# A change to a kernel

A Trainium2 kernel in raw Bass. Each change is traced through the code before it is run; then its result is given, and at the end why.

## The inputs

From the reference program:

~~~python
D_MODEL = 1024
BATCH = 1
SEQ = 256
DEPTH = 1
N_MEM = 256
SSD_EXPAND = 2
D_INNER = SSD_EXPAND * D_MODEL
SSD_HEAD_DIM = 64
SSD_HEADS = D_INNER // SSD_HEAD_DIM
SSD_GROUPS = 4
SSD_STATE = 128
CONV_WIDTH = 4
SSD_CHUNK = 128
XBC_DIM = D_INNER + 2 * SSD_GROUPS * SSD_STATE
MLA_HEADS = 16
QK_NOPE_DIM = 64
QK_ROPE_DIM = 32
QK_HEAD_DIM = QK_NOPE_DIM + QK_ROPE_DIM
V_HEAD_DIM = 64
Q_LORA_RANK = 384
KV_LORA_RANK = 256
ROPE_THETA = 10000.0
Q_BLOCK = 128
XA_HEADS = 4
XA_HEAD_DIM = D_MODEL // XA_HEADS
N_EXPERT_GROUPS = 4
EXPERTS_PER_GROUP = 8
N_EXPERTS = N_EXPERT_GROUPS * EXPERTS_PER_GROUP
TOP_K = 2
D_EXPERT = 256
RMS_EPS = 1e-6
IN_SPLITS = (D_INNER, XBC_DIM, SSD_HEADS, Q_LORA_RANK, KV_LORA_RANK, QK_ROPE_DIM, D_MODEL, D_MODEL)
IN_PROJ_DIM = D_INNER + XBC_DIM + SSD_HEADS + Q_LORA_RANK + KV_LORA_RANK + QK_ROPE_DIM + 2 * D_MODEL
PLE_DIM = 256
MIX_WIDTH = D_MODEL
HG_WIDTH = D_MODEL // 2
HG_HEADS = 4
HG_DK = HG_WIDTH // HG_HEADS
HG_CHUNK = 64
def setup_inputs(seed=0):
    out = dict(first_inputs(seed))
    for name, value in second_inputs(seed + 1).items():
        if name != "x":
            out[name + "_2"] = value
    return out
def setup_inputs(seed=0):
    import zlib
    import numpy as np
    out = dict(_drawn_inputs(seed))
    spreads = {}
    factors = {'ssd_norm': 3.183,
     'q_a_norm': 8.0,
     'kv_a_norm': 4.364,
     'norm_xattn': 5.792,
     'norm_mem': 3.575,
     'b_router_group': 22.523,
     'b_router_expert': 25.839,
     'hg_out_norm_2': 2.814,
     'norm_moe': 6.75,
     'sb_out_norm_2': 2.807}
    for name, (base, spread) in spreads.items():
        noise = np.random.default_rng([zlib.crc32(name.encode()), seed]).standard_normal(out[name].shape)
        drawn = base * np.exp(spread * noise) if base else spread * noise
        out[name] = jnp.asarray(drawn.astype(out[name].dtype))
    for name, factor in factors.items():
        out[name] = (out[name] * factor).astype(out[name].dtype)
    return out
~~~

## The kernel

This version passes the check below. Parts that the changes do not touch are left out, as marked.

~~~python
import itertools
import numpy as np
import concourse.bass as bass
from concourse import mybir
F32 = mybir.dt.float32
F32R = mybir.dt.float32r
I32 = mybir.dt.int32
U8 = mybir.dt.uint8
ALU = mybir.AluOpType
ACT = mybir.ActivationFunctionType
AX = mybir.AxisListType
KB = 1024
# ... lines 13 to 18 left out
class Marks:
# ... lines 20 to 25 left out
    def did(self, name, *label, by=1):
        self.count[name] = self.count.get(name, 0) + by
        if label:
            self.value[label] = name, self.count[name]
        return self.sem(name), by
# ... lines 31 to 35 left out
    def now(self, name):
        return self.sem(name), self.count.get(name, 0)
# ... lines 38 to 40 left out
    def wait_ge(self, sem, n):
        if sem is None:
            assert isinstance(self.e, Idle), n
            return
        key = sem.name
        if self.done.get(key, 0) < n:
            self.done[key] = n
            self.e.wait_ge(sem, n)
# ... lines 49 to 62 left out
class Banks:
# ... lines 64 to 68 left out
    def take(self, *use, among=(0, 1, 2, 3, 4, 5, 6, 7)):
        i = self.turn.get(among, 0)
        self.turn[among] = i + 1
        b = among[i % len(among)]
        n = self.uses.get(b, 0)
        self.uses[b] = n + 1
        self.of[use] = b
        self.marks.value["emptied", *use] = f"{self.name}{b}", n + 1
        return self.tiles[b], (self.marks.sem(f"{self.name}{b}"), n)
    def ps(self, *use):
        return self.tiles[self.of[use]]
    def emptied(self, *use):
        return self.marks.did(f"{self.name}{self.of[use]}")
def constants():
    p = np.arange(128)
    ident = np.eye(128, dtype=np.float32)
    qk = np.where(p[None, :] <= p[:, None], 0.0, NEG).astype(np.float32)
    sl = np.where(p[None, :] >= p[:, None], 0.0, NEG).astype(np.float32)
    st = np.where(p[None, :] > p[:, None], 0.0, NEG).astype(np.float32)
    tri = (p[:, None] >= p[None, :]).astype(np.float32)
    perm = np.zeros((128, 128), np.float32)
# ... lines 90 to 94 left out
    inv = (np.float32(10000.0) ** (-(np.arange(16, dtype=np.float32)) / np.float32(16))).astype(np.float32)
    extra = np.zeros((128, 128), np.float32)
    extra[:, 0] = inv[p % 16]
    extra[:, 1] = np.where(p % 32 < 16, -1.0, 1.0)
    extra[:, 8:40] = np.arange(32, dtype=np.float32)[None, :]
    extra[:, 40:72] = 32 - np.arange(32, dtype=np.float32)[None, :]
    cst = np.concatenate([ident, qk, sl, st, tri, perm, extra], axis=1)
    masks = np.zeros((128, 7, 128), np.float32)
    for i in range(7):
        L = 2 << i
# ... lines 105 to 112 stand in the diff
           "ffn_post_norm_2", "hg_lower_gamma_2")
def turned(a):
    return a.T.reshape(-1, 128, a.shape[0]).transpose(1, 0, 2).reshape(128, -1)
def columns(a):
    return a.reshape(-1, 128).T
def ffn_order():
    order = [(name, c) for c in range(2) for name in ("gate", "up")]
    for c in range(11):
        order += [("gate", c + 2), ("down", c), ("up", c + 2)] if c < 9 else [("down", c)]
    return order
def weights(I):
# ... lines 124 to 131 left out
    add("dt", np.tile(w_in[:, 5120:5152], 4), slice(None))
# ... lines 133 to 135 left out
    add("ck", np.concatenate([w_in[:, 5664:5792], np.tile(w_in[:, 5792:5824], 4)], axis=1), slice(None))
# ... lines 137 to 139 left out
    for q in range(4):
        w = I["w_q_b"][0][:, 384 * q:384 * q + 384].reshape(3, 128, 4, 96).transpose(1, 0, 2, 3)
        nope, rope, swap = w[..., :64], w[..., 64:], np.concatenate([w[..., 80:], w[..., 64:80]], axis=-1)
        heads = [np.concatenate([rope, swap, nope] if h % 2 else [nope, rope, swap], axis=-1)[:, :, h] for h in range(4)]
        parts.append(("q_b", 3, np.stack(heads, axis=2).reshape(128, -1)))
# ... lines 145 to 174 left out
def build(nc, I, out, parts, vectors):
    at = [(nc.sbuf_base + 63) // 64 * 64]
    def sb(name, shape, dt, offset=None):
        n = 1 if dt == U8 else 4
        for s in shape[1:]:
            n *= s
        if offset is None:
            offset = at[0]
            at[0] += (n + 63) // 64 * 64
        return nc.alloc_sbuf_tensor_at(name, shape, dt, offset=offset)
# ... lines 185 to 190 left out
    xu_at = at[0]
    XUh, XUl = sb("XUh", [128, 8, 256], F32R), sb("XUl", [128, 8, 256], F32R)
    H = sb("H", [128, 8, 256], F32)
# ... lines 194 to 217 left out
    psum = [nc.alloc_psum_tensor(f"ps{i}", [128, 512], F32) for i in range(8)]
    marks = Marks(nc)
    did, at_, now = marks.did, marks.at, marks.now
    bank, sbank, dbank, tbank, ebank = (Banks(marks, psum, n) for n in ("bank", "sbank", "dbank", "tbank", "ebank"))
# ... lines 222 to 234 left out
    expert = {(n, e): i for n in ("gate", "up", "down") for e, i in enumerate(place["e_" + n])}
# ... lines 236 to 272 left out
    def plain_of(i):
        return raw_of(i).rearrange("p (a b) -> p a b", a=pieces[i][1])
# ... lines 275 to 279 left out
    final_pre = vec[:, nvec:nvec + 8]
# ... lines 281 to 306 left out
    memT = sb("memT", [128, 8, 256], F32, xu_at)
# ... lines 308 to 317 left out
    ohs, sel = R("ohs", [128, 2, 2, 32], F32, 19 * KB), R("sel", [128, 2, 32], F32, 19 * KB + 512)
    pgrp, comb = sb("pgrp", [128, 8, 2, 2], F32, sm_at), sb("comb", [128, 2, 128], F32, cs_at)
    combT, posrow = sb("combT", [128, 256], F32, cs_at + KB), R("posrow", [128, 2, 256], F32, 74 * KB)
    slots, wsl = R("slots", [128, 144], F32, 72 * KB), R("wsl", [128, 16], F32, 72 * KB + 576)
    strict = R("strict", [128, 128], F32, 74 * KB)
    eq = [R("speq0", [128, 256], F32, 72 * KB + 640), sb("speq1", [128, 128], F32, cst_at + 5 * 512)]
# ... lines 324 to 329 stand in the diff
    T8d = sb("T8d", [128, 8, 256], F32, xu_at)
    dhs = [sb(f"moehs{j}", [128, 2, 256], F32, xu_at + (8 + 2 * j) * KB) for j in range(4)]
    reset, masks = R("reset", [128, 1024], F32, 70 * KB), sb("masks", [128, 896], U8, rbase + 75 * KB)
    hq, hz = R("hq", [128, 4, 256], F32, 0), R("hz", [128, 4, 256], F32, 4 * KB)
    hv, hg = R("hv", [128, 2, 512], F32, 8 * KB), R("hg", [128, 4, 256], F32, 12 * KB)
    sq, sk = R("sq", [128, 4, 256], F32, 16 * KB), R("sk", [128, 4, 256], F32, 20 * KB)
# ... lines 336 to 341 left out
    XP, r1 = R("XP", [128, 8, 256], F32, 0), R("r1", [128, 256], F32, 74 * KB)
# ... lines 343 to 367 left out
    def halves(ps, a=2):
        return ps[:, :].rearrange("p (a n) -> p a n", a=a)
# ... lines 370 to 372 left out
    def pe_program(pe):
        w = Once(pe)
        def triple(ps, h, l, xh, xl, kt, ready=None, start=True, stop=True, loose=False):
# ... lines 376 to 385 left out
        def chunk(name, c, xh, xl, kt, ready, nt=2, banks=bank, among=(0, 1, 2, 3, 4, 5, 6, 7), between=None, lead=False):
# ... lines 387 to 400 left out
            t.then_inc(*did("w_used", "used", i))
        def chunks_late(name, cs, xh, xl, kt, ready, late, between=None, lead=False):
            pss = {}
            for part in (range(late), range(late, kt)):
                for c in cs:
# ... lines 406 to 421 left out
                    if kt - 1 in part:
                        t.then_inc(*did("w_used", "used", i))
                    elif c == cs[0] and between is not None:
                        between()
        def chunk_tok(name, c, xh, xl, kt, ready, banks=bank):
# ... lines 427 to 436 left out
            t.then_inc(*did("w_used", "used", i))
# ... lines 438 to 446 left out
        def chunk_plain(i, x, ready, *use, among=(0, 1, 2, 3, 4, 5, 6, 7), ks=(0, 1, 2, 3, 4, 5, 6, 7), banks=ebank,
# ... lines 448 to 453 left out
            w.wait_ge(*at_("loaded", i))
# ... lines 455 to 460 left out
            t.then_inc(*did("w_used", "used", i))
# ... lines 462 to 469 left out
        def slim(i, ps):
            wt = plain_of(i)
            w.wait_ge(*at_("loaded", i))
# ... lines 473 to 475 left out
            t.then_inc(*did("w_used", "used", i))
        ps, free = bank.take("dt")
        slim(first["dt"], ps[:, 0:256])
        ps, free = bank.take("n_mix", "ms")
# ... lines 480 to 483 left out
        ps, free = bank.take("dtk")
# ... lines 485 to 733 left out
        ps, free = bank.take("n_moe", "ms")
# ... lines 735 to 748 left out
        ps, free = bank.take("rank")
# ... lines 750 to 755 left out
        ps, free = bank.take("count")
# ... lines 757 to 766 left out
        joined = marks.count["w_used"]
# ... lines 768 to 786 left out
        ps, free = ebank.take("rcol")
# ... lines 788 to 900 left out
        ps, free = ebank.take("n_post1", "ms")
# ... lines 902 to 908 left out
        ps, free = ebank.take("ffn", "gate", 0, among=(0, 1, 2, 3))
# ... lines 910 to 940 left out
        ps, free = ebank.take("n_ffn", "ms", among=(0, 1, 2, 3))
# ... lines 942 to 964 left out
        ps, free = ebank.take("n_post2", "ms", among=(4, 5, 6, 7))
# ... lines 966 to 984 left out
    def pe_dense(pe, w):
        for use in routed:
            w.wait_ge(*at_("emptied", *use))
        ps, free = dbank.take("dcombT", among=(0, 1, 2, 3))
# ... lines 989 to 993 left out
        ps, free = dbank.take("rrow", among=(0, 1, 2, 3))
# ... lines 995 to 1003 left out
        def up(n, e):
# ... lines 1005 to 1014 left out
            else:
                t.then_inc(*did("w_used", "used", i))
        def down(e):
            i = expert["down", e]
            x = plain_of(i)
            w.wait_ge(*at_("loaded", i))
# ... lines 1021 to 1026 left out
            if e < 28:
                t.then_inc(*did("w_used", "used", i))
# ... lines 1029 to 1041 left out
    def pe_sparse(pe, w):
        for use in routed:
            w.wait_ge(*at_("emptied", *use))
        def gather(g):
            for q in range(2):
# ... lines 1047 to 1050 left out
                for j in range(2):
                    w.wait_ge(*at_("moe", "pg", g, j))
# ... lines 1053 to 1056 left out
                t.then_inc(*did("moe_pe", "gx", g, q))
# ... lines 1058 to 1066 left out
        def turn_positions():
# ... lines 1068 to 1071 left out
            t.then_inc(*did("moe_pe", "moe", "combT"))
        def spread_positions():
            ps, free = sbank.take("posrow", among=(5,))
            w.wait_ge(*free)
            w.wait_ge(*at_("moe", "combT_out"))
            for k in range(2):
                t = pe.matmul(ps[:, 256 * k:256 * k + 256], ident[0:64, 32 + k:33 + k].broadcast_to([64, 128]), combT[0:64, :])
            t.then_inc(*did("moe_pe", "moe", "posrow"))
        def up(g, between=None):
            ps, free = sbank.take("up", g, among=(0, 1))
            w.wait_ge(*free)
            for n, name in enumerate(("gate", "up") if g < 7 else ("gate",)):
                if n and between is not None:
                    between()
                for e in range(4 * g, 4 * g + 4):
                    w.wait_ge(*at_("loaded", expert[name, e]))
                for k in range(8):
                    w.wait_ge(*at_("emptied", "gx", g, k // 4))
                    for e in range(4):
# ... lines 1091 to 1093 left out
                        if k == 7:
                            t.then_inc(*did("w_used", "used", expert[name, 4 * g + e]))
# ... lines 1096 to 1102 left out
        def down(g):
            dps = []
# ... lines 1105 to 1109 left out
            for e in range(4 * g, 4 * g + 4):
                w.wait_ge(*at_("loaded", expert["down", e]))
            for f in range(2):
                for k in range(2):
                    for e in range(4):
# ... lines 1115 to 1117 left out
                        if f == k == 1:
                            t.then_inc(*did("w_used", "used", i))
        def scatter(g):
            for _, free in yb:
                w.wait_ge(*free)
            w.wait_ge(*at_("moe", "pt", g))
            w.wait_ge(*at_("emptied", "down", g, 0))
            w.wait_ge(*at_("emptied", "down", g, 1))
            for d in range(8):
                ps = yb[d // 2][0][:, 256 * (d % 2):256 * (d % 2) + 256]
                c = slice(128 * d, 128 * d + 128)
                t = pe.matmul(ps, Y[:, c], PT[:, :], start=g == 0 and d % 2 == 0, stop=False, skip_group_check=True)
# ... lines 1130 to 1134 left out
        for g in range(7):
            up(g, between=first_tables if g == 0 else None)
            if g == 0:
                spread_positions()
                yb = [sbank.take("sy", j, among=(4 + j,)) for j in range(4)]
# ... lines 1140 to 1143 left out
            down(g)
        scatter(6)
        up(7)
    def pe_last(pe, w):
        for e in range(28, 32):
            w.wait_ge(*at_("loaded", expert["up", e]))
        for k in range(8):
            for e in range(4):
                o = 32 * e
                t = pe.matmul(psum[0][o:o + 32, 256:512], Xg[:, k, o:o + 32], plain_of(expert["up", 28 + e])[:, k, :],
                              start=k == 0, stop=k == 7)
                if k == 7:
                    t.then_inc(*did("w_used", "used", expert["up", 28 + e]))
        w.wait_ge(*at_("last", "act"))
        w.wait_ge(*at_("last", "shs"))
        ps, free = tbank.take("turn", among=(0,))
# ... lines 1160 to 1186 stand in the diff
        def table(name):
            if state["table"] != name:
                state["table"] = name
                act.preload_act_table_set(name)
        def copy(out, in_, **kw):
            return act.activation(out, in_, ACT.Copy, **kw)
        def ahead(last, stop):
            while state["split"] <= last and state["split"] < stop:
# ... lines 1195 to 1198 left out
                w.wait_ge(*at_("loaded", i))
# ... lines 1200 to 1204 left out
                copy(h[:, 0:n], r).then_inc(*did("w_hi", "hi", i))
        def upcoming(name, c, stop=moe0):
            ahead(first[name] + c + 2, stop)
        def norm(nm, src, nt, D, gain, src_at, free_at, ng=1, hs=None, banks=bank):
# ... lines 1209 to 1213 left out
            act.activation(T8[:, 0:m, :], src[:, 0:m, :], ACT.Square).then_inc(*did("norm_act", nm, "sq" if n % 2 == 0 else "squares"))
            w.wait_ge(*at_("dma", "const"))
            for k in range(k1, n):
                t = copy(T8b[:, k, :], src[:, k, :], scale=gain[:, k:k + 1])
            if k1 < n:
                t.then_inc(*did("norm_act", nm, "gain"))
# ... lines 1220 to 1223 left out
            act.activation(r, ps[:, 0:256 * ng], ACT.Ln, scale=1.0 / D, bias=epsc).then_inc(*banks.emptied(nm, "ms"))
            w.wait_ge(*at_("emptied", nm, "ms"))
            act.activation(r, r, ACT.Exp, scale=-0.5).then_inc(*did("norm_act", nm, "r"))
            yield
            if hs is not None:
                for i, (k0, k1) in enumerate(cuts):
                    w.wait_ge(*at_(nm, "dst", i))
                    copy(hs[:, k0:k1, :], T8b[:, k0:k1, :]).then_inc(*did("norm_act", nm, "hi", i))
# ... lines 1232 to 1234 left out
        def square(nm, dst, src, c):
            act.activation(dst[:, 2 * c:2 * c + 2, :], src, ACT.Square).then_inc(*did("norm_act", nm, "sq", c))
        def root(nm, r, banks, D=1024):
            table(LOGEXP)
            w.wait_ge(*at_(nm, "ms"))
            act.activation(r, banks.ps(nm, "ms")[:, 0:256], ACT.Ln, scale=1.0 / D, bias=epsc).then_inc(*banks.emptied(nm, "ms"))
            w.wait_ge(*at_("emptied", nm, "ms"))
            act.activation(r, r, ACT.Exp, scale=-0.5).then_inc(*did("norm_act", nm, "r"))
        def gained(nm, src, gain, c):
            for k in (2 * c, 2 * c + 1):
                copy(XP[:, k, :], src[:, k, :], scale=gain[:, k:k + 1]).then_inc(*did("norm_act", nm, "x", k))
        def upper_x(nm, c):
            f = slice(2 * c, 2 * c + 2)
            w.wait_ge(*at_(nm, "x", 2 * c + 1))
            copy(XUh[:, f, :], XP[:, f, :]).then_inc(*did("norm_act", nm, "hi", c))
        def evac(dst, *use, func=ACT.Copy, banks=bank):
            w.wait_ge(*at_("used", first[use[0]] + use[1]))
            act.activation(dst, halves(banks.ps(*use)), func).then_inc(*banks.emptied(*use))
# ... lines 1253 to 1261 left out
        for c in range(4):
            w.wait_ge(*at_("n_mix", "dst", c))
            copy(XUh[:, 2 * c:2 * c + 2, :], T8b[:, 2 * c:2 * c + 2, :]).then_inc(*did("norm_act", "n_mix", "hi", c))
# ... lines 1265 to 1268 left out
        w.wait_ge(*now("dt_act"))
        act.activation(s2, s2, ACT.Exp, scale=-1.0).then_inc(*did("dt_act"))
        w.wait_ge(*now("dt_act"))
        act.activation(s3, s2, ACT.Ln, scale=1.0, bias=1.0).then_inc(*did("dt_act", "dt", "ln"))
# ... lines 1273 to 1286 left out
        for name, c0, n in (("bc", 16, 4), ("xs", 0, 8)):
            for c in range(n):
# ... lines 1289 to 1291 left out
                for j in range(2):
# ... lines 1293 to 1295 left out
                    if turn > 4:
                        w.wait_ge(*now("conv_act"))
                    act.activation(x, bank.ps(name, c)[:, 256 * j:256 * j + 256], ACT.Identity,
                                   scale=cw[:, 72 + f:73 + f], bias=cb[:, f:f + 1]).then_inc(*did("conv_act", "conv", "tap3", f))
# ... lines 1300 to 1306 left out
        copy(kpe[:, :], bank.ps("ck", 0)[:, 256:512]).then_inc(*bank.emptied("ck", 0))
        def ssd():
            yield
            for g in range(4):
# ... lines 1311 to 1323 left out
                act.activation(M[:, 1, :, :], M[:, 1, :, :], ACT.Exp, scale=-1.0).then_inc(*did("ssd_act", "ssd", "e", g, 1))
# ... lines 1325 to 1394 left out
        for q in range(2):
            upcoming("kv_b", q)
            for r in range(2):
# ... lines 1398 to 1403 left out
                copy(kn[1][64:128, a:a + 2, :], ps[64:128, :, :]).then_inc(*bank.emptied("kn", q, r))
            for j in range(2):
                w.wait_ge(*(at_("v", q, 0) if j == 0 else at_("used", first["kv_b"] + q)))
                copy(V[:, j, 512 * q:512 * q + 512], bank.ps("v", q, j)[:, :]).then_inc(*bank.emptied("v", q, j))
# ... lines 1408 to 1416 left out
        def turned_p(g):
# ... lines 1418 to 1420 left out
            for j in range(2):
                copy(PT0[:, 2 * j:2 * j + 2, :], halves(bank.ps("pT", g, j))).then_inc(*bank.emptied("pT", g, j))
            copy(PT1[:, :, :], halves(bank.ps("pT", g, 2), 4)).then_inc(*bank.emptied("pT", g, 2))
        def values(g):
            w.wait_ge(*at_("o", g))
            copy(OAh[:, 2 * g:2 * g + 2, :], halves(bank.ps("o", g))).then_inc(*did("mla_act", "mla", "oh", g))
# ... lines 1427 to 1448 left out
        def mix_upper(c):
            w.wait_ge(*at_("mix", "sum", c))
            copy(MXh[:, 2 * c:2 * c + 2, :], G[:, 2 * c:2 * c + 2, :]).then_inc(*did("mix_act", "mix", "hi", c))
# ... lines 1452 to 1484 left out
        for c in range(4):
            upcoming("xv", c)
            w.wait_ge(*at_("used", first["xv"] + c))
            copy(v2[:, :, 256 * c:256 * c + 256], halves(bank.ps("xv", c))).then_inc(*bank.emptied("xv", c))
            if c == 2:
                for mj in range(2):
                    for r in range(2):
                        w.wait_ge(*at_("xa_pT", mj, r))
                        copy(PXT[mj][:, 2 * r:2 * r + 2, :], halves(bank.ps("xpT", mj, r))).then_inc(*bank.emptied("xpT", mj, r))
        for hd in range(4):
            w.wait_ge(*at_("xa_o", hd))
            copy(OXh[:, 2 * hd:2 * hd + 2, :], halves(bank.ps("xo_h", hd))).then_inc(*did("xa_act", "xa", "oh", hd))
        for c in range(4):
# ... lines 1498 to 1501 left out
            if c < 3:
                for k in (2 * c, 2 * c + 1):
                    t = copy(T8b[:, k, :], H[:, k, :], scale=col["norm_moe"][:, k:k + 1])
                t.then_inc(*did("norm_act", "n_moe", "x", c))
# ... lines 1506 to 1508 left out
        act.activation(rmoe, sums, ACT.Ln, scale=1.0 / 1024, bias=epsc).then_inc(*bank.emptied("n_moe", "ms"))
        w.wait_ge(*at_("emptied", "n_moe", "ms"))
        act.activation(rmoe, rmoe, ACT.Exp, scale=-0.5).then_inc(*did("norm_act", "n_moe", "r"))
        w.wait_ge(*at_("n_moe", "r"))
        for q in range(2):
            for j in range(2):
                w.wait_ge(*at_("xtok", j, q))
                copy(XT[:, j, 512 * q:512 * q + 512], bank.ps("xtok", j, q)[:, :], scale=rmoe[:, j:j + 1]).then_inc(*bank.emptied("xtok", j, q))
# ... lines 1517 to 1527 left out
        joined = marks.count["last_act"]
        marks.count["last_act"] = counted.get("last_act", 0)
        state["table"] = None
        with act.If(most <= CAP):
            act_sparse(act, w, copy, table)
        assert marks.count["last_act"] == joined
# ... lines 1534 to 1548 stand in the diff
        gf = col["norm_final"]
        for c in range(4):
            for k in (2 * c, 2 * c + 1):
                t = act.activation(sqb[:, k, :], H[:, k, :], ACT.Square, scale=gf[:, k:k + 1])
            t.then_inc(*did("norm_act", "n_pre2", "sq", c))
        ahead(first["hq"] + 1, end)
        w.wait_ge(*at_("n_pre2", "ms"))
        ps = ebank.ps("n_pre2", "ms")
        act.activation(rs[:, 256:512], ps[:, 0:256], ACT.Ln, scale=1.0 / 1024, bias=epsc).then_inc(*did("norm_act"))
        w.wait_ge(*now("norm_act"))
        act.activation(ru[:, :], rs[:, 256:512], ACT.Exp, scale=-1.0).then_inc(*did("norm_act", "n_final", "r_2"))
        act.activation(r1[:, :], rs[:, 256:512], ACT.Exp, scale=-0.5).then_inc(*did("norm_act", "n_final", "r"))
        w.wait_ge(*at_("n_pre2", "mean"))
        act.activation(rs[:, 0:256], ru[:, :], ACT.Ln, bias=epsc).then_inc(*did("norm_act"))
        w.wait_ge(*now("norm_act"))
        act.activation(rs[:, 0:256], rs[:, 0:256], ACT.Exp, scale=-0.5).then_inc(*did("norm_act", "n_pre2", "r2"))
        ahead(first["sq"], end)
        def chain(t):
            t.then_inc(*did("hg_act"))
            w.wait_ge(*now("hg_act"))
# ... lines 1569 to 1571 left out
        chain(act.activation(he1[:, :, :], he1[:, :, :], ACT.Exp, scale=-1.0))
        act.activation(he1[:, :, :], he1[:, :, :], ACT.Ln, bias=1.0, scale=1.0).then_inc(*did("hg_act", "hg", "soft"))
# ... lines 1574 to 1576 left out
        chain(act.activation(he1[:, :, :], he1[:, :, :], ACT.Exp, scale=-1.0))
        act.activation(he1[:, :, :], he1[:, :, :], ACT.Ln, bias=1.0, scale=1.0).then_inc(*did("hg_act", "hg", "logf"))
# ... lines 1579 to 1595 left out
        def soft_z(g):
# ... lines 1597 to 1599 left out
            w.wait_ge(*now("sb_act"))
            act.activation(Sp, Sp, ACT.Exp, scale=-1.0).then_inc(*did("sb_act"))
            w.wait_ge(*now("sb_act"))
            act.activation(Sp, Sp, ACT.Ln, bias=1.0, scale=1.0).then_inc(*did("sb_act", "sb", "ln", g))
        def stick_a(g):
            w.wait_ge(*at_("emptied", "srem", 4 * g + 3))
            act.activation(Zs[g], Zs[g], ACT.Exp).then_inc(*did("sb_act", "sb", "a", g))
# ... lines 1607 to 1637 left out
        for nm, x, k0 in (("n_sb", "osb", 4), ("n_hg", "oh", 0)):
            for q in range(2):
                k = k0 + 2 * q
                w.wait_ge(*at_(x, q))
                act.activation(T8[:, k:k + 2, :], halves(ebank.ps(x, q)), ACT.Square).then_inc(*did("norm_act", nm, "squares"))
# ... lines 1643 to 1648 left out
        def upper_mix(i):
            w.wait_ge(*at_("mi", "x", 2 * i))
            w.wait_ge(*at_("mi", "x", 2 * i + 1))
            copy(MIh[:, 4 * i:4 * i + 4, :], T8b[:, 4 * i:4 * i + 4, :]).then_inc(*did("mi_act", "mi", "hi", i))
# ... lines 1653 to 1678 left out
        copy(PTh[:, :, :], pT[:, :, :]).then_inc(*did("ffn_act", "pt", "hi"))
# ... lines 1680 to 1683 left out
        def up_act(c):
            w.wait_ge(*at_("emptied", "ffn", "up", c))
            if c > 1:
                w.wait_ge(*at_("used", ffn["down", c - 2]))
            copy(fah[c % 2][:, :, :], fhs[c % 2][:, :, :]).then_inc(*did("ffn_act", "ffn", "hi", c))
# ... lines 1689 to 1733 left out
                copy(Xg[:, 4 * q:4 * q + 4, :], halves(sbank.ps("gx", g, q), 4)).then_inc(*sbank.emptied("gx", g, q))
# ... lines 1735 to 1757 left out
                copy(posrow[:, :, :], halves(sbank.ps("posrow"))).then_inc(*sbank.emptied("posrow"))
# ... lines 1759 to 1766 left out
            copy(Y[:, 0:512], sbank.ps("down", g, 0)[:, :]).then_inc(*sbank.emptied("down", g, 0))
    def dve_program(dve):
# ... lines 1769 to 2170 left out
        def residual(name, c):
            w.wait_ge(*at_("used", first[name] + c))
            dve.tensor_tensor(H[:, 2 * c:2 * c + 2, :], H[:, 2 * c:2 * c + 2, :], halves(bank.ps(name, c)), ALU.add).then_inc(*bank.emptied(name, c))
# ... lines 2174 to 2193 left out
        for j in range(2):
            sj = sm[:, 32 * j:32 * j + 32]
            w.wait_ge(*at_("xa_sc", j))
            for r in range(2):
                dve.tensor_scalar(Px[j][:, 2 * r:2 * r + 2, :], halves(bank.ps("xsc", j, r)), 1.0 / 16, None, ALU.mult).then_inc(*bank.emptied("xsc", j, r))
# ... lines 2199 to 2208 left out
        for hd in range(4):
            w.wait_ge(*at_("xa", "oh", hd))
            rest(OXl[:, 2 * hd:2 * hd + 2, :], halves(bank.ps("xo_h", hd)), OXh[:, 2 * hd:2 * hd + 2, :]).then_inc(*bank.emptied("xo_h", hd))
# ... lines 2212 to 2230 left out
        def r_(t):
            t.then_inc(*did("route_dve"))
            w.wait_ge(*now("route_dve"))
# ... lines 2234 to 2267 left out
        ps = bank.ps("rank")
# ... lines 2269 to 2278 left out
        for j in range(2):
            dve.tensor_scalar(eq[j][:, 0:128], iota128, comb[:, j, 32:33], None, ALU.is_equal).then_inc(*did("route_dve", "eq", j))
        for j in range(2):
            w.wait_ge(*at_("eq", j))
            dve.scalar_tensor_tensor(out=Pg[:, j, :], in0=iota128, scalar=comb[:, j, 33:34], in1=eq[j][:, 0:128],
                                     op0=ALU.is_equal, op1=ALU.add).then_inc(*did("route_dve", "moe", "pg", 0, j))
# ... lines 2285 to 2298 left out
            dve_dense(dve, w)
        w.done = dict(held_)
        joined = marks.count["last_dve"]
        marks.count["last_dve"] = counted.get("last_dve", 0)
        with dve.If(most <= CAP):
# ... lines 2304 to 2315 stand in the diff
        for c in range(4):
# ... lines 2317 to 2324 stand in the diff
        w.wait_ge(*now("norm_dve"))
        dve.tensor_tensor(T8[:, 0:2, :], T8[:, 0:2, :], T8[:, 2:4, :], ALU.add).then_inc(*did("norm_dve", "n_final", "acc"))
        ahead(first["hq"], end)
        add_squares("n_pre2", sqb)
        ahead(first["hq"] + 1, end)
        lA = lb[:, 24:28].unsqueeze(2).broadcast_to([128, 4, 256])
        diag = [SC0[:, :, 0:128], SC1[:, :, :]]
        w.wait_ge(*at_("n_pre2", "ms"))
        w.wait_ge(*at_("n_final", "r_2"))
        dve.scalar_tensor_tensor(out=ru[:, :], in0=ebank.ps("n_pre2", "ms")[:, 256:512], scalar=1.0 / 1024, in1=ru[:, :],
                                 op0=ALU.mult, op1=ALU.mult).then_inc(*ebank.emptied("n_pre2", "ms"))
        marks.value["n_pre2", "mean"] = marks.value["emptied", "n_pre2", "ms"]
        w.wait_ge(*at_("n_final", "r"))
        w.wait_ge(*at_("n_pre2", "r2"))
        dve.tensor_tensor(ru[:, :], r1[:, :], rs[:, 0:256], ALU.mult).then_inc(*did("norm_dve", "n_pre2", "r"))
        w.wait_ge(*at_("n_pre2", "r"))
# ... lines 2341 to 2365 left out
        w.wait_ge(*at_("n_pre2", "turned"))
        rows = ebank.ps("rcol")[:, 0:256].rearrange("p (j n) -> p j n", j=2)[:, :, 0]
        dve.tensor_scalar(rcol8, rows, 0.125, None, ALU.mult).then_inc(*did("norm_dve", "n_pre2", "col8"))
# ... lines 2369 to 2410 left out
        def hgrn_scores(lv):
            if lv == 7:
                w.wait_ge(*at_("hsc", 7))
                dve.tensor_copy(SC0[:, :, 128:256], halves(ebank.ps("hsc", 7), 4)).then_inc(*ebank.emptied("hsc", 7))
                return
            mk = masks[:, 128 * lv:128 * lv + 128].unsqueeze(1).broadcast_to([128, 4, 128])
            for j in range(2):
                w.wait_ge(*at_("hsc", lv, j))
                w.wait_ge(*(at_("emptied", "hsc", lv - 1, j) if lv else at_("emptied", "hdiag", j)))
                dve.copy_predicated(diag[j], mk, halves(ebank.ps("hsc", lv, j), 4)).then_inc(*ebank.emptied("hsc", lv, j))
        def stick_z(g):
            Z = Zs[g]
            w.wait_ge(*at_("n_pre2", "col8"))
# ... lines 2424 to 2431 left out
        def stick_sp(g):
            w.wait_ge(*at_("sb", "ln", g))
            w.wait_ge(*at_("emptied", "sz", 4 * g + 3))
            dve.scalar_tensor_tensor(out=Sps[g], in0=Zs[g], scalar=0.0, in1=Sps[g], op0=ALU.max, op1=ALU.add).then_inc(*did("sb_dve", "sb", "sp", g))
# ... lines 2436 to 2447 left out
        for j in range(2):
            w.wait_ge(*at_("hdiag", j))
            dve.tensor_tensor(diag[j], halves(ebank.ps("hdiag", j), 4), id4, ALU.mult).then_inc(*ebank.emptied("hdiag", j))
# ... lines 2451 to 2502 left out
        w.wait_ge(*now("mi_dve"))
# ... lines 2504 to 2520 left out
        dve.tensor_copy(mx[:, 6:8, :], halves(ebank.ps("w_out2", 3))).then_inc(*ebank.emptied("w_out2", 3))
# ... lines 2522 to 2529 left out
        w.wait_ge(*at_("pt", "hi"))
        rest(PTl[:, :, :], pT[:, :, :], PTh[:, :, :]).then_inc(*did("ffn_dve", "pt", "lo"))
        def gate_dve(c):
# ... lines 2533 to 2537 left out
            dve.tensor_tensor(fhs[s][:, :, :], halves(ebank.ps("ffn", "gate", c)), ru2, ALU.mult).then_inc(*ebank.emptied("ffn", "gate", c))
        def up_dve(c):
# ... lines 2540 to 2542 left out
            dve.tensor_tensor(fhs[s][:, :, :], fhs[s][:, :, :], halves(ebank.ps("ffn", "up", c)), ALU.mult).then_inc(*ebank.emptied("ffn", "up", c))
# ... lines 2544 to 2553 left out
        for c in range(4):
            w.wait_ge(*(at_("ffn_y", c) if c < 3 else at_("used", ffn["down", 10])))
            dve.tensor_tensor(ff[:, 2 * c:2 * c + 2, :], halves(ebank.ps("ff", c)), ru2, ALU.mult).then_inc(*ebank.emptied("ff", c))
# ... lines 2557 to 2564 left out
        for c in range(4):
            f = slice(2 * c, 2 * c + 2)
            w.wait_ge(*at_("hx", "hi", c))
            rest(XUl[:, f, :], H[:, f, :], XUh[:, f, :]).then_inc(*did("ffn_dve", "hx", "lo", c))
        ahead(first["ple_gate"] + 2, end)
        def last(f, c):
            dve.tensor_tensor(pg[:, f, :], pg[:, f, :], pp[:, f, :], ALU.mult).then_inc(*did("ffn_dve"))
            w.wait_ge(*now("ffn_dve"))
            dve.tensor_tensor(H[:, f, :], H[:, f, :], pg[:, f, :], ALU.add).then_inc(*did("ffn_dve", "ple", "h", c))
        for c in range(3):
            w.wait_ge(*at_("emptied", "ple_gate", c))
            w.wait_ge(*at_("emptied", "ple_proj", c))
            last(slice(2 * c, 2 * c + 2), c)
# ... lines 2578 to 2580 left out
        for j in range(2):
            w.wait_ge(*at_("emptied", "ple_last", j))
            last(slice(6 + j, 7 + j), 3 + j)
    def dve_dense(dve, w):
        w.wait_ge(*at_("dense", "rrow"))
        for k in range(8):
            t = dve.scalar_tensor_tensor(out=T8d[:, k, :], in0=H[:, k, :], scalar=col["norm_moe"][:, k:k + 1], in1=dbank.ps("rrow")[:, 0:256],
                                         op0=ALU.mult, op1=ALU.mult)
        t.then_inc(*dbank.emptied("rrow"))
        for e in range(32):
            x = dhs[e % 4][:, :, :]
            w.wait_ge(*at_("emptied", "dup", "gate", e))
            w.wait_ge(*(at_("used", expert["up", e]) if e < 28 else at_("dense", "up", e)))
            dve.tensor_tensor(x, x, halves(dbank.ps("dup", "up", e)), ALU.mult).then_inc(*dbank.emptied("dup", "up", e))
            w.wait_ge(*at_("emptied", "dup", "up", e))
            w.wait_ge(*at_("cbt", e))
            dve.tensor_tensor(x, x, dbank.ps("cbt", e)[:, 0:256].unsqueeze(1).broadcast_to([128, 2, 256]),
                              ALU.mult).then_inc(*dbank.emptied("cbt", e))
# ... lines 2599 to 2606 stand in the diff
            for j in range(2):
                w.wait_ge(*now("moe_dve"))
                dve.tensor_scalar(eq[j][:, 0:128], iota128, pgrp[:, g, j, 0:1], None, ALU.is_equal).then_inc(*did("moe_dve"))
                w.wait_ge(*now("moe_dve"))
                dve.scalar_tensor_tensor(out=Pg[:, j, :], in0=iota128, scalar=pgrp[:, g, j, 1:2], in1=eq[j][:, 0:128],
                                         op0=ALU.is_equal, op1=ALU.add).then_inc(*did("moe_dve", "moe", "pg", g, j))
        w.wait_ge(*at_("route", "free"))
# ... lines 2614 to 2619 stand in the diff
                w.wait_ge(*at_("used", expert["up", 31]))
            t = dve.scalar_tensor_tensor(out=shs[:, :], in0=shs[:, :], scalar=wsl[:, g:g + 1],
                                         in1=(sbank.ps("up", g) if g < 7 else psum[0])[:, 256:512], op0=ALU.mult, op1=ALU.mult)
            if g < 7:
# ... lines 2624 to 2629 stand in the diff
            w.wait_ge(*now("moe_dve"))
            if g:
# ... lines 2632 to 2640 stand in the diff
                w.wait_ge(*at_("scattered", g - 1))
            dve.tensor_copy(Y[:, 512:1024], sbank.ps("down", g, 1)[:, :]).then_inc(*sbank.emptied("down", g, 1))
    def pool_program(pool):
        w = Once(pool)
        pool.memset(ones[:, :], 1.0).then_inc(*did("in_pool", "ones"))
        w.wait_ge(*at_("dma", "x", 3))
# ... lines 2647 to 2670 left out
        pool.tensor_copy(kn[1][0:64, :, :], kpe[0:64, :].unsqueeze(1).broadcast_to([64, 8, 256])).then_inc(*did("mla_pool"))
        w.wait_ge(*at_("used", first["ssd_out"] + 7))
        pool.tensor_copy(kn[0][64:128, :, :], kpe[64:128, :].unsqueeze(1).broadcast_to([64, 8, 256])).then_inc(*did("mla_pool", "mla", "k_rope"))
        w.wait_ge(*at_("used", first["gate_mla"] + 3))
        pool.dma_start(memT[:, :, :], I["c_mem"].rearrange("p (k n) -> p k n", k=8)).then_inc(*did("mem", "dma", "mem", by=16))
        w.wait_ge(*at_("used", first["xv"] + 3))
# ... lines 2677 to 2683 stand in the diff
        pool.dma_start(pT[:, :, :], I["c_p"].rearrange("p (k n) -> p k n", k=2)).then_inc(*did("p", "dma", "p", by=16))
    def sp_program(sp):
        w = Once(sp)
        def load(i):
            if since[i] is not None:
                w.wait_ge(*at_(*since[i]))
            o, kt, n = pieces[i]
            sp.dma_start(raw_of(i), I["c_weights"][o:o + 128 * kt * n].rearrange("(p n) -> p n", p=128)).then_inc(
                *did("%s%d" % home[i], "loaded", i, by=16))
        for c in range(4):
            f = slice(2 * c, 2 * c + 2)
            sp.dma_start(H[:, f, :], I["c_x"][:, 512 * c:512 * c + 512].rearrange("p (k n) -> p k n", k=2)).then_inc(
# ... lines 2696 to 2704 left out
        for c in range(3):
            w.wait_ge(*at_("ple", "h", c))
            sp.dma_start(out[:, 512 * c:512 * c + 512].rearrange("p (k n) -> p k n", k=2), H[:, 2 * c:2 * c + 2, :]).then_inc(*did("out", by=16))
        for j in range(2):
            w.wait_ge(*at_("ple", "h", 3 + j))
            sp.dma_start(out[:, 1536 + 256 * j:1792 + 256 * j], H[:, 6 + j, :]).then_inc(*did("out", "dma", "out", by=16))
# ... lines 2711 to 2738 left out
    I = {k: np.asarray(v) for k, v in inputs.items()}
# ... lines 2740 to 2755 left out
~~~

## The check

Each version is built for the chip and then run in the instruction-level simulator with its race detector on. The run must end, and the outputs must be finite and agree with the reference within bounds. A version can fail by a data race, a semaphore race, a deadlock, NaN or inf, wrong values, a read of memory that it has not written, or a refusal by the build. The simulator fills memory that was never written with NaN and refuses most reads of bytes that still belong to an earlier tile.

## Change 1, to the kernel above

~~~diff
--- before.py
+++ after.py
@@ -105,8 +105,9 @@
         same = (p[:, None] // L) == (p[None, :] // L)
         masks[:, i, :] = same & ((p[:, None] % L) < L // 2) & ((p[None, :] % L) >= L // 2)
     reset = np.tile((np.arange(1024) % 64 != 0).astype(np.float32)[None, :], (128, 1))
+    strips = 128 * 7 + 32 * np.arange(8)[None, :] + p[:, None] % 32
     slots = np.concatenate([np.tile(np.arange(128, dtype=np.float32)[None, :], (128, 1)),
-                            (128 * np.arange(16)[None, :] + p[:, None]).astype(np.float32)], axis=1)
+                            (128 * np.arange(8)[None, :] + p[:, None]).astype(np.float32), strips.astype(np.float32)], axis=1)
     return {"c_slots": slots, "c_mat": cst, "c_masks": masks.reshape(128, 7 * 128).astype(np.uint8), "c_reset": reset}
 VECTORS = ("conv_w", "conv_b", "norm_mix", "ssd_norm", "q_a_norm", "kv_a_norm", "norm_xattn", "norm_mem", "norm_moe",
            "norm_final", "attn_pre_norm_2", "hg_out_norm_2", "sb_out_norm_2", "attn_post_norm_2", "ffn_pre_norm_2",
@@ -324,6 +325,7 @@
     XT = sb("XT", [128, 2, 1024], F32, xu_at)
     Y = sb("Y", [128, 1024], F32, xu_at + 8 * KB)
     Xg = sb("Xg", [128, 8, 128], F32, xu_at + 12 * KB)
+    PTq, Yq = sb("PTq", [128, 4, 256], F32, xu_at), sb("Yq", [128, 4, 256], F32, xu_at + 8 * KB)
     Pg, shs = sb("Pg", [128, 2, 128], F32, rs_at), sb("sphs", [128, 256], F32, rs_at + KB)
     aT, PT = sb("aT", [128, 2, 128], F32, rs_at + 2 * KB), sb("PT_", [128, 256], F32, cst_at + 512)
     iota128, sid = slots[:, 0:128], slots[:, 128:144]
@@ -1160,27 +1162,25 @@
         for k in range(2):
             t = pe.transpose(ps[:, 128 * k:128 * k + 128], shs[:, 128 * k:128 * k + 128], ident)
         t.then_inc(*did("last_pe", "last", "turn"))
-        dps = [tbank.take("down", f, among=(2 + f,))[0] for f in range(2)]
         w.wait_ge(*at_("emptied", "turn"))
-        for e in range(28, 32):
-            w.wait_ge(*at_("loaded", expert["down", e]))
-        for f in range(2):
+        w.wait_ge(*at_("last", "pt"))
+        for e in range(4):
+            i = expert["down", 28 + e]
+            w.wait_ge(*at_("loaded", i))
             for k in range(2):
-                for e in range(4):
-                    o = 32 * e
-                    i = expert["down", 28 + e]
-                    t = pe.matmul(dps[f][o:o + 32, :], aT[:, k, o:o + 32], plain_of(i)[:, k, 512 * f:512 * f + 512], start=k == 0, stop=k == 1)
-                    if f == k == 1:
-                        t.then_inc(*did("w_used", "used", i))
-                    elif k == 1 and e == 3:
-                        t.then_inc(*did("last_pe", "last", "down"))
-        w.wait_ge(*at_("last", "pt"))
-        for d in range(8):
-            w.wait_ge(*at_("emptied", "down", d // 4))
-            ps = psum[4 + d // 2][:, 256 * (d % 2):256 * (d % 2) + 256]
-            t = pe.matmul(ps, Y[:, 128 * d:128 * d + 128], PT[:, :], start=False, stop=True, skip_group_check=True)
-            if d % 2:
-                t.then_inc(*did("last_pe", "last", "y", d // 2))
+                for q in range(4):
+                    o = 32 * q
+                    t = pe.matmul(psum[2 + e % 2][o:o + 32, 0:256], aT[:, k, 32 * e:32 * e + 32], plain_of(i)[:, k, 256 * q:256 * q + 256],
+                                  start=k == 0, stop=k == 1)
+            t.then_inc(*did("w_used", "used", i))
+            for h in range(2):
+                w.wait_ge(*at_("last", "half", e, h))
+                for q in range(4):
+                    o = 32 * q
+                    t = pe.matmul(psum[4 + q][:, 256 * h:256 * h + 256], Yq[o:o + 32, e, 128 * h:128 * h + 128], PTq[o:o + 32, e, :],
+                                  start=False, stop=e == 3, skip_group_check=True)
+                    if e == 3:
+                        t.then_inc(*did(f"last_y{q}", "last", "y", q, h))
     def act_program(act):
         w = Once(act)
         state = {"table": None, "split": 0}
@@ -1534,15 +1534,16 @@
         w.done = held_
         w.wait_ge(*at_("last", "turn"))
         copy(aT[:, :, :], halves(tbank.ps("turn")[:, 0:256])).then_inc(*tbank.emptied("turn"))
-        w.wait_ge(*at_("last", "down"))
-        copy(Y[:, 0:512], tbank.ps("down", 0)[:, :]).then_inc(*tbank.emptied("down", 0))
+        for e in range(4):
+            w.wait_ge(*at_("used", expert["down", 28 + e]))
+            copy(Yq[:, e, 128:256], psum[2 + e % 2][:, 128:256]).then_inc(*did("right_act", "last", "half", e, 1))
         state["table"], state["split"] = LOGEXP, moe1
         end = len(pieces)
         w.wait_ge(*at_("dt", "final_pre"))
         ahead(first["hz"] + 1, end)
-        for c in range(4):
-            w.wait_ge(*at_("moe", "added", c))
-            gained("n_pre2", H, final_pre, c)
+        for k in range(8):
+            w.wait_ge(*at_("moe", "added", k))
+            copy(XP[:, k, :], H[:, k, :], scale=final_pre[:, k:k + 1]).then_inc(*did("norm_act", "n_pre2", "x", k))
         for c in range(4):
             upper_x("n_pre2", c)
         ahead(first["hq"], end)
@@ -2304,12 +2305,13 @@
             dve_sparse(dve, w)
         assert marks.count["last_dve"] == joined
         w.done = held_
-        w.wait_ge(*at_("used", expert["down", 31]))
-        dve.tensor_copy(Y[:, 512:1024], tbank.ps("down", 1)[:, :]).then_inc(*tbank.emptied("down", 1))
-        for j in range(4):
-            w.wait_ge(*at_("last", "y", j))
-            dve.tensor_tensor(H[:, 2 * j:2 * j + 2, :], H[:, 2 * j:2 * j + 2, :], halves(psum[4 + j]), ALU.add).then_inc(
-                *did("joined", "moe", "added", j))
+        for e in range(4):
+            w.wait_ge(*at_("used", expert["down", 28 + e]))
+            dve.tensor_copy(Yq[:, e, 0:128], psum[2 + e % 2][:, 0:128]).then_inc(*did("left_dve", "last", "half", e, 0))
+        for k in range(8):
+            w.wait_ge(*at_("last", "y", k // 2, k % 2))
+            dve.tensor_tensor(H[:, k, :], H[:, k, :], psum[4 + k // 2][:, 256 * (k % 2):256 * (k % 2) + 256], ALU.add).then_inc(
+                *did("joined", "moe", "added", k))
         state["split"] = moe1
         end = len(pieces)
         ahead(first["hz"] + 1, end)
@@ -2317,8 +2319,8 @@
             lower_x("n_pre2", c)
         for i in range(2):
             f = slice(4 * i, 4 * i + 4)
-            for c in (2 * i, 2 * i + 1):
-                w.wait_ge(*at_("moe", "added", c))
+            for k in range(4 * i, 4 * i + 4):
+                w.wait_ge(*at_("moe", "added", k))
             dve.tensor_tensor(T8[:, f, :], H[:, f, :], H[:, f, :], ALU.mult).then_inc(*did("norm_dve", "n_final", "sq"))
         w.wait_ge(*at_("n_final", "sq"))
         dve.tensor_tensor(T8[:, 0:4, :], T8[:, 0:4, :], T8[:, 4:8, :], ALU.add).then_inc(*did("norm_dve"))
@@ -2599,8 +2601,8 @@
             marks.value["dense", "scaled", e] = marks.value["emptied", "cbt", e]
         w.wait_ge(*at_("dense", "ended"))
         dve.memset(Xg[:, :, :], 0.0).then_inc(*did("dense_dve", "dense", "xg"))
+        dve.memset(PTq[:, :, :], 0.0).then_inc(*did("last_dve", "last", "pt"))
         dve.memset(shs[:, :], 0.0).then_inc(*did("last_dve", "last", "shs"))
-        dve.memset(PT[:, :], 0.0).then_inc(*did("last_dve", "last", "pt"))
     def dve_sparse(dve, w):
         def gather(g):
             w.wait_ge(*at_("gw", g - 1))
@@ -2614,6 +2616,15 @@
         for g in range(8):
             if g < 7:
                 gather(g + 1)
+            if g == 7:
+                w.wait_ge(*at_("gx", 7, 1))
+                for e in range(4):
+                    dve.tensor_scalar(PTq[:, e, :], posrow[:, 0, :], sid[:, 8 + e:9 + e], None, ALU.is_equal).then_inc(*did("moe_dve"))
+                w.wait_ge(*now("moe_dve"))
+                for e in range(4):
+                    t = dve.scalar_tensor_tensor(out=PTq[:, e, :], in0=posrow[:, 1, :], scalar=sid[:, 8 + e:9 + e], in1=PTq[:, e, :],
+                                                 op0=ALU.is_equal, op1=ALU.add)
+                t.then_inc(*did("last_dve", "last", "pt"))
             w.wait_ge(*at_("moe", "silu", g))
             w.wait_ge(*at_("emptied", "gw", g))
             if g == 7:
@@ -2624,6 +2635,7 @@
                 t.then_inc(*sbank.emptied("up", g))
             else:
                 t.then_inc(*did("last_dve", "last", "shs"))
+                return
             w.wait_ge(*at_("emptied", "posrow"))
             w.wait_ge(*now("moe_dve"))
             dve.tensor_scalar(eq[0][:, :], posrow[:, 0, :], sid[:, g:g + 1], None, ALU.is_equal).then_inc(*did("moe_dve"))
@@ -2632,9 +2644,6 @@
                 w.wait_ge(*at_("scattered", g - 1))
             t = dve.scalar_tensor_tensor(out=PT[:, :], in0=posrow[:, 1, :], scalar=sid[:, g:g + 1], in1=eq[0][:, :],
                                          op0=ALU.is_equal, op1=ALU.add)
-            if g == 7:
-                t.then_inc(*did("last_dve", "last", "pt"))
-                return
             t.then_inc(*did("moe_dve", "moe", "pt", g))
             w.wait_ge(*at_("used", expert["down", 4 * g + 3]))
             if g:
@@ -2677,7 +2686,7 @@
         pool.dma_start(wr[:, :, :], I["c_router"].rearrange("p (k n) -> p k n", k=8)).then_inc(*did("router", "dma", "router", by=16))
         w.wait_ge(*at_("xa_pT", 1, 1))
         pool.dma_start(slots[:, :], I["c_slots"]).then_inc(*did("slots", "dma", "slots", by=16))
-        w.wait_ge(*at_("moe", "added", 3))
+        w.wait_ge(*at_("moe", "added", 7))
         pool.dma_start(masks[:, :], I["c_masks"]).then_inc(*did("reset", by=16))
         pool.dma_start(reset[:, :], I["c_reset"]).then_inc(*did("reset", "dma", "reset", by=16))
         w.wait_ge(*at_("emptied", "osb", 1))
~~~

### Trace

1. Hunks in order.
 - `constants`: `slots` columns 136:144 change from `128*arange(8..15)+p` to `strips` = 896+32c+p%32. The width stays 144.
 - New tiles: `PTq` [128,4,256] F32 (4 KB per partition) at `xu_at`, over `XT`, `T8d` and `XUh`. `Yq` (4 KB) at `xu_at + 8 * KB`, over `Y`, `XUl` and `dhs`.
 - `pe_last`: the down product goes expert by expert into `psum[2 + e % 2]`, columns 0:256, quadrant q. The scatter uses K=32 row tiles into `psum[4 + q]`, and signals per half on `last_y{q}`.
 - ACT: right-half copies on `right_act`; `XP` copies per k.
 - DVE join: left-half copies on `left_dve`; eight additions into `H`.
 - `n_final` squares: waits renumbered to eight.
 - `dve_dense`: `PTq` memset instead of `PT`, placed before `shs`.
 - `dve_sparse`: at g=7 `PTq` is built before `shs`, and the return moves up.
 - Pool: `added 3` becomes `added 7`.

2. Strips. Is the slot arithmetic right? Expert 28+e holds slots 32e..32e+31 of group 7, that is 896+32e+r. On partition 32q+r, `sid[:, 8 + e:9 + e]` holds 896+32e+r. `PTq[32q+r, e, n]` is then 1 where either `posrow` entry equals that slot, the same table in each quadrant. `sid` begins at column 128, so column 8+e is slot column 136+e, which is a strip. The visible loops read `sid[:, g:g+1]` only for g<7. This closes for the printed code.

3. Overlap of `PTq` with `XT`. Can DVE overwrite `XT` while a gather still reads it? DVE runs `w.wait_ge(*at_("gx", 7, 1))`, and PE sets that with `t.then_inc(*did("moe_pe", "gx", g, q))` on the last matmul of gather 7 that reads `XT`. The Trainium skill's TensorE page says matmuls start and complete in program order, so all `XT` reads are over. On the dense side `w.wait_ge(*at_("dense", "ended"))` stands before the memset. `posrow` lies at 74 KB of the other region, and was waited for at g=0 by `emptied posrow`. In-place reuse is held by `w.wait_ge(*now("moe_dve"))` between the two loops. Closed.

4. Overlap of `Yq` with `Y`. Scatter 6 reads `Y` on PE before `up(7)` and `pe_last`. ACT and DVE write `Yq` only after `at_("used", expert["down", 28 + e])`, a later PE matmul. Closed by PE completion order.

5. Counts on `last_dve`. Dense gives pt=1, shs=2. Sparse at g=7 gives pt=1 (on the second loop's last `t`), then shs=2 and return. Both branches agree, so the assertion on `joined` is kept. PE waits for `shs`, then `pt`. No cycle appears: gather 7's `pg` is issued before DVE waits on `gx 7,1`.

6. Down matmuls. For e=0, k=0, q=0..3: output `psum[2][32q:32q+32, 0:256]`, stationary `aT[:, 0, 0:32]`, moving `plain_of(i)[:, 0, 256q:256q+256]`, `start` True. Then k=1 adds. Each quadrant has one group open, and zero regions are per bank × quadrant, so the four starts do not clear each other. e=1 uses bank 3. e=2 returns to bank 2 after PE has waited for `half 0,0` and `half 0,1`, so both readers are done. e=3 is likewise for bank 3.

7. Scatter operands. `Yq[o:o+32, e, 128h:128h+128]` and `PTq[o:o+32, e, :]` start in the same quadrant. Output `psum[4+q][:, 256h:256h+256]` is feature block d=2q+h, matching the columns 256q+128h of the down product. Do different row tiles share a bank? Row tile q writes only bank 4+q. Closed.

8. Readers of the down bank. ACT: `w.wait_ge(*at_("used", expert["down", 28 + e]))`, then `copy(Yq[:, e, 128:256], psum[2 + e % 2][:, 128:256])`. DVE: the same wait, then `dve.tensor_copy(Yq[:, e, 0:128], psum[2 + e % 2][:, 0:128])`. For e=0 both read bank 2 on all four quadrants, released by the same increment. Is there an order between them? ACT increments `right_act`, DVE increments `left_dve`; only PE waits on either. Neither engine waits on the other. The columns differ, but the Trainium skill's PSUM page says any two engines on one bank × quadrant at once collide, ScalarE read against VectorE read included, and disjoint columns too. For e=1, 2 and 3 the pattern repeats on banks 3, 2 and 3. The replaced code sent ACT to `down 0` (bank 2) and DVE to `down 1` (bank 3). This suspicion stays open as a fault.

9. Final additions against the scatter. At e=3, h=0 PE writes `psum[4+q][:, 0:256]` and increments `last_y{q}` to 1. Then h=1 waits only for `half 3,1`, ACT's copy, and writes `psum[4+q][:, 256:512]`. DVE at k=0 waits for `last y 0,0`, value 1, and reads `psum[4][:, 0:256]`. Does anything hold PE's write of `psum[4][:, 256:512]` until that read ends? PE's next waits name `half` only, never `added`. So a PE write and a DVE read of bank 4 can overlap in all quadrants. With k=2 (bank 5) the same holds if h=1 is late. At k=7 PE has nothing left. The replaced code incremented only after `d % 2`, when both halves of a bank were written. This is a second conflict of the same kind.

10. Accumulation bits. `start=False` adds onto banks 4–7 as the replaced lines did, and the new writes cover the same columns and partitions. Who set those bits on the dense path lies in omitted lines, and the change does not alter it.

11. Downstream. `XP[:, k, :]` waits `added k`, and the labels `("n_pre2", "x", k)` remain. `upper_x` overwrites `PTq` only after ACT has passed `added 7`, which follows the last scatter matmuls. DVE's `lower_x` follows its own eight waits. The pool wait moves to 7. Whether any `since` entry names `added` is in omitted lines.

12. Weighing. Values, overlaps and counters close. Two unordered PSUM bank accesses remain. The one met first is step 8: ACT and DVE are released by one increment into one bank, with no semaphore between them, on every run of the tail. Step 9 follows. The forecast is a race failure through a PSUM bank conflict; the doubt is whether the detector counts two reads of disjoint columns, though step 9 supplies a write against a read.

Verdict before the run: it fails with a data race (chance of passing: 21 in 100).

### Result

The version failed with a data race.

~~~text
PsumBankConflict: PSUM bank conflict (core 0): Activation READ(ps2) and the earlier DVE READ(ps2) both use PSUM bank 2, partitions 0-31, and nothing orders them: the earlier instruction is DVE instruction #557 and engine Activation is only synchronized with DVE instructions through #556.
Prior Instruction I-12490 : DVE TensorCopy wait:S[s_w_used]>=163 out=[dt.float32@Yq_167_set:[[1024, 128], [1, 128]]] in=[dt.float32@ps2_set:[[512, 128], [1, 128]]]  update:S[s_left_dve]++1
Current Instruction I-10803 : ACT Activation wait:S[s_w_used]>=163 out=[dt.float32@Yq_167_set+128:[[1024, 128], [1, 128]]] in=[dt.float32@ps2_set+128:[[512, 128], [1, 128]], 0, 1, 0] func=ActivationFunctionType.Copy  update:S[s_right_act]++1
~~~

## Trying a fix

Step 8 found it: both waits, s_w_used>=163, release the two READs of ps2, and Activation knows DVE only through #556, while Yq's left copy is #557. ACT must wait for DVE's half. Step 9's write against read of banks 4 to 7 needs mending too.

~~~diff
--- before.py
+++ after.py
@@ -1537,4 +1537,5 @@
         for e in range(4):
             w.wait_ge(*at_("used", expert["down", 28 + e]))
+            w.wait_ge(*at_("last", "half", e, 0))
             copy(Yq[:, e, 128:256], psum[2 + e % 2][:, 128:256]).then_inc(*did("right_act", "last", "half", e, 1))
         state["table"], state["split"] = LOGEXP, moe1
@@ -2310,5 +2311,5 @@
             dve.tensor_copy(Yq[:, e, 0:128], psum[2 + e % 2][:, 0:128]).then_inc(*did("left_dve", "last", "half", e, 0))
         for k in range(8):
-            w.wait_ge(*at_("last", "y", k // 2, k % 2))
+            w.wait_ge(*at_("last", "y", k // 2, 1))
             dve.tensor_tensor(H[:, k, :], H[:, k, :], psum[4 + k // 2][:, 256 * (k % 2):256 * (k % 2) + 256], ALU.add).then_inc(
                 *did("joined", "moe", "added", k))
~~~

ACT now reads each down bank only after left_dve reaches e + 1, and DVE adds from bank 4 + q only after last_y{q} reaches 2, when PE has finished both halves. No cycle arises: DVE's copy waits for PE alone, and PE's scatter waits for the copies. No count changes. What remains is a fault that the early stop hid, in the reused XT and Y bytes or in left-out lines; the printed waits cover those, so passing is likely. Chance of passing: 86 in 100.

The patched version passed the check.

The pass confirms that the patched version meets the check; it was not run on a chip. The patch cures the fault: each down bank has one reader at a time, and DVE adds only after both halves of a bank are written. It gives up the overlap of the two copies for one expert, and the per-half start of the final additions. No run tested the second hunk alone, so its need rests on the code. The printed code shows no other place to mend.

## Why change 1 failed

Disjoint columns give no protection. The rule that decides the case is on the Trainium skill's PSUM page: two different engines on one bank × quadrant at once conflict, two reads included. Before the change each down bank had one reader: ACT took `down 0` in bank 2 and DVE took `down 1` in bank 3.

A chip would be harmed where the reads overlap: the page records ScalarE-read with VectorE-read raising `PSUM_COLLISION`, and says that colliding readers mostly get wrong data. This kernel was not run on a chip.

The trace in hindsight. The forecast was right, and step 8, which holds, decided it. The doubt in step 12, whether two reads of disjoint columns count, is settled by the message: they do.

Step 9's second conflict, PE writing `psum[4][:, 256:512]` while DVE reads `psum[4][:, 0:256]`, was not reached, so no run shows it. The patched version closes it by waiting for `"last", "y", k // 2, 1`, the second half, before either addition from a bank.

Steps 10 and 11 leave the dense path's accumulation bits and the `since` entries to left-out lines; the first run stopped before its outputs could be compared. The passing run shows no fault on the branch of `most <= CAP` that it took. The printed text does not tell which branch that was, so the dense path's bits may be untested.

To carry over. When a change splits the evacuation of one PSUM bank between ScalarE and VectorE, or signals a reader after half a bank while TensorE still writes the other half, check order by bank × quadrant rather than by columns. Two reads by different engines of one bank × quadrant count as a conflict when nothing orders one after the other, and being released by the same increment does not order them.
